# Gated convolution, two gated feed-forward layers and windowed attention on 1024 tokens

A Trainium2 kernel in Tile, and a series of changes to it. Each change is traced through the code, then its result is given.

The kernel keeps the activations as eight `X` tiles of 128 channels by 1024 tokens and runs a convolution layer, a channel mixer, an attention layer and a second channel mixer. Products on TensorE use operands split into a high and a low F32R part, with three matmuls per piece, and the mixers combine seven block products per two-by-two group of blocks. A `line` object holds the plan: `work` places TensorE pieces one after another in modelled time, and `at` queues the ScalarE, VectorE, GpSimd and DMA steps at chosen times. The attention layer makes keys, values and queries block by block, turns the keys and queries on TensorE, and runs 32 units of scores, softmax with a sink, and values. Most tags have one slot and a few have two, so a new tile waits for the release of the earlier one, and Tile derives the semaphores from the accesses in code order.

## The inputs

The reference program's inputs, by name, type and shape:

~~~text
x: float32 [1, 1024, 1024]
conv_w_in: float32 [1, 1024, 3072]
conv_w: float32 [1, 3, 1024]
conv_w_out: float32 [1, 1024, 1024]
attn_w_qkv: float32 [1, 1024, 1536]
attn_q_gain: float32 [1, 64]
attn_k_gain: float32 [1, 64]
attn_sinks: float32 [1, 16]
attn_w_o: float32 [1, 1024, 1024]
norm_mixer: float32 [2, 1024]
norm_ffn: float32 [2, 1024]
ffn_w_gate_up: float32 [2, 1024, 5632]
ffn_w_down: float32 [2, 2816, 1024]
~~~

## The kernel

This version passes the check below. Parts that the changes do not touch are left out, as marked.

~~~python
import heapq
from collections import deque
from contextlib import ExitStack
from types import SimpleNamespace
import concourse.bass as bass
import concourse.tile as tile
from concourse import mybir
from concourse._compat import with_exitstack
F32 = mybir.dt.float32
F32R = mybir.dt.float32r
AF = mybir.ActivationFunctionType
ALU = mybir.AluOpType
P = 128
D = 1024
T = 1024
NK = D // P
NB = T // P
HD = 64
NH = 16
DFF = 2816
NF = DFF // P
NCONV = 3
EPS = 1e-6
MASKED = -1e30
NKV = 4
SLOPES = [2.0 ** (-8.0 * (h + 1) / NH) for h in range(NH)]
QUAD = NH // NKV
C_GAIN = 0
C_CONV = C_GAIN + 4 * NK
C_SINK = C_CONV + NCONV * NK
C_QG = C_SINK + NH
C_KG = C_QG + 1
C_ONES = C_KG + 1
C_ID = C_ONES + 1
C_OWN = C_ID + P
C_END = C_OWN + P
WARM = 9
KINDS = 7
SUMS = {2: 3, 3: 0, 5: 2, 6: 1}
GROUP = 4
HALF = T // 2
RING = 8
PAIRS = NF // 2
SLOTS = (PAIRS + 1) // 2
MM = 0.2265
LEAD = 13.0
@with_exitstack
def trunk_kernel(ctx: ExitStack, tc: tile.TileContext, xT, small, table, w_in, w_out, w_kv, w_q, w_o, w_gu, w_dn, out):
    nc = tc.nc
    sb = ctx.enter_context(tc.tile_pool(name="sb", bufs=1))
    pm = ctx.enter_context(tc.tile_pool(name="pm", bufs=1, space=bass.MemoryType.PSUM))
    dve, act, pool, pe = nc.vector, nc.scalar, nc.gpsimd, nc.tensor
    uid = [0]
    acc_tags = deque(f"acc{i}" for i in range(4))
    def slot(tag, shape=(P, D), dtype=F32, bufs=1):
        uid[0] += 1
        return sb.tile(list(shape), dtype, tag=tag, name=f"{tag}_{uid[0]}", bufs=bufs)
    def pair_slot(tag):
        return slot(tag, (P, 2, D), F32R)
    def bank(tag):
        uid[0] += 1
        if tag == "acc":
            tag = acc_tags[0]
            acc_tags.rotate(-1)
        return pm.tile([P, 512], F32, tag=tag, name=f"{tag}_{uid[0]}", bufs=1)
    def plain(ap):
        return ap.bitcast(F32)
    class Weights:
        def __init__(self, tags=None):
            self.tags = tags
            self.raw = slot(tags[0]) if tags else slot("WR", bufs=2)
            self.hi = self.lo = None
        def alloc(self):
            if self.tags:
                self.hi, self.lo = (slot(t, dtype=F32R) for t in self.tags[1:])
                return
            self.hi = slot("WH", dtype=F32R, bufs=2)
            self.lo = slot("WL", dtype=F32R, bufs=2)
        def load(self, src, k0, n):
            c = slice(k0 * P, (k0 + n) * P)
            nc.sync.dma_start(self.raw[:, c].rearrange("p (k c) -> p k c", c=P), src)
# ... lines 82 to 102 left out
    SPARE = ("P0", "P1")
    class Acc:
        def __init__(self, tags=("acc", "acc")):
            self.parts = [(bank(tags[h]), slice(h * 512, h * 512 + 512)) for h in range(len(tags))]
        def half(self, h):
            return self.parts[h][0]
    def product_step(ps, w, xs, k, first, last):
# ... lines 110 to 119 left out
        yield
    def product(ps, w, operands, n=None):
        n = n or len(operands)
        for k in range(n):
            yield from product_step(ps, w, operands[k], k, k == 0, k == n - 1)
    def product_by_halves(ps, w, operands, n, chunk):
        i = 0
        for k0 in range(0, n, chunk):
            for h in (0, 1):
                c = slice(h * 512, h * 512 + 512)
                if k0 == 0:
                    ps.parts.append((bank("acc"), c))
                for k in range(k0, k0 + chunk):
                    kc = slice(k * P, (k + 1) * P)
                    for j, (wp, xp) in enumerate(((w.hi, 0), (w.hi, 1), (w.lo, 0))):
                        pe.matmul(
                            ps.half(h),
                            wp[:, kc],
                            operands[k][:, xp, c],
                            start=k == 0 and j == 0,
                            stop=k == n - 1 and j == 2,
                        )
                        if i % 2:
                            yield
                        i += 1
    def run(gen):
        for _ in gen:
            pass
    def times(out_t, ps, in1):
        for src, c in ps.parts:
            dve.tensor_tensor(out_t[:, c], src, in1[:, c], ALU.mult)
    cst = slot("cst", (P, C_END))
    nc.scalar.dma_start(cst[:, :C_SINK], small[:, :C_SINK])
    for tag in [f"XS{k}" for k in range(NK)] + [f"A{k}" for k in range(6)]:
        pair_slot(tag)
    for tag in ("WR", "WH", "WL"):
        slot(tag, bufs=2)
    for tag in [f"G{k}" for k in range(12)]:
        slot(tag, (P, D + 8) if tag == "G2" else (P, D))
    for tag in ("s0", "s1"):
        slot(tag, (P, HALF))
    X = [slot(f"X{k}") for k in range(NK)]
    ident = cst[:, C_ID : C_ID + P]
    ones = cst[:, C_ONES : C_ONES + 1]
    own = cst[:, C_OWN : C_OWN + P].bitcast(mybir.dt.int32)
    state = {}
    def finish_x(stage, m, first, hi_eng=act, ss_eng=pool, parts=1):
        g = cst[:, C_GAIN + stage * NK + m : C_GAIN + stage * NK + m + 1]
        if first:
            state["xs"] = {}
        xs = pair_slot(f"XS{m}")
        state["xs"][m] = xs
        cs = [slice(i * D // parts, (i + 1) * D // parts) for i in range(parts)]
        for c in cs:
            if hi_eng is act:
                act.activation(xs[:, 0, c], X[m][:, c], AF.Copy, scale=g)
            else:
                hi_eng.tensor_scalar(xs[:, 0, c], X[m][:, c], g, None, ALU.mult)
        for c in cs:
            dve.scalar_tensor_tensor(xs[:, 1, c], X[m][:, c], g, plain(xs[:, 0, c]), ALU.mult, ALU.subtract)
        if first:
            state["ss"] = slot("G1")
# ... lines 182 to 229 left out
    def add_x(m, ps):
        for src, c in ps.parts:
            dve.tensor_tensor(X[m][:, c], src, X[m][:, c], ALU.add)
# ... lines 233 to 237 left out
    def issue_behind(op, other, reason):
        info = mybir.DependencyInfo(mybir.DependencyClass.NoSync, mybir.DependencyReason.DATA)
        tc.add_manual_dep(op.ins, other.ins.name, info, reason=reason)
    def conv_layer():
# ... lines 242 to 245 left out
        def load_b(k, n):
            wb.load_pairs(w_in[0], k, n)
        def load_parts(k, n):
            load_b(k, n)
            wx.load_pairs(w_in[2 * NK], k, n)
            wc.load_pairs(w_in[NK], k, n)
        def load_x(k, c=slice(0, D)):
            nc.sync.dma_start(X[k][:, c], xT[k * P : (k + 1) * P, c])
        act.preload_act_table_set("natural_log_exp_and_others")
# ... lines 255 to 341 left out
            def copy(i):
                if not it:
                    it["x"] = slot(tag)
                act.copy(it["x"][:, halves[i]], ps.half(i))
# ... lines 346 to 353 left out
        def t_sum(out_, a, b):
            dve.tensor_tensor(out_(), a(), b(), ALU.subtract)
        def part(p, odd, h):
            return lambda: X[2 * p + odd][:, halves[h]]
        def t2(p):
            def get():
                if p // 2 not in T2:
                    T2[p // 2] = slot("WL", (P, 2, HALF), bufs=2)
                return T2[p // 2][:, p % 2]
# ... lines 363 to 394 left out
        Y = {}
# ... lines 396 to 410 left out
        def gate(j, h, src):
            c = halves[h]
            dve.tensor_tensor(Y[j][:, c], src(), Y[j][:, c], ALU.mult)
# ... lines 414 to 432 left out
            def sa(i):
                return units[u, "sa"][:, halves[i]]
            def add(x):
                dve.tensor_tensor(x(), get(), x(), ALU.add)
            s3 = lambda: units[u, "s3"]
            flat = lambda: units[u, "sa"]
            def c22():
                dve.tensor_tensor(s3(), units[u, "b"], s3(), ALU.add)
            if k == 0:
                def f():
                    units[u, "sa"] = slot(sa_tags[u])
                    act.copy(sa(0), get())
# ... lines 445 to 455 left out
                def f():
                    units[u, "s3"] = slot(f"s{u % 2}", (P, HALF))
                    act.copy(s3(), get())
# ... lines 459 to 505 left out
            def load1():
                units[u, "w1"] = slot("WR", (P, 2, 4 * P), bufs=2)
                nc.sync.dma_start(units[u, "w1"], srcs[0])
            def load2():
                units[u, "w2"] = slot("WH", (P, 2, 4 * P), bufs=2)
                nc.sync.dma_start(units[u, "w2"], srcs[1])
# ... lines 512 to 539 left out
        R = {}
        def back(name, tag, t):
            def load():
                R[name] = slot(tag)
                nc.sync.dma_start(R[name], kept[name])
            def mult(h):
                dve.tensor_tensor(R[name][:, halves[h]], R[name][:, halves[h]], rows[h], ALU.mult)
# ... lines 547 to 549 left out
        def gate_back(j, name):
            dve.tensor_tensor(Y[j], R[name], Y[j], ALU.mult)
# ... lines 552 to 571 left out
        def load_again(m, t):
            def load():
                X[m] = slot(f"X{m}")
                load_x(m)
# ... lines 576 to 627 left out
        def at(self, t, f, *args):
            self.n += 1
            heapq.heappush(self.heap, (t, self.n, f, args))
        def work(self, n, f, *args):
            self.parts.append((self.end, f, args))
            self.end += n * MM
# ... lines 634 to 642 left out
    def sums_of(a11, a12, a21, a22, s2, s3, s1, s4):
# ... lines 644 to 648 left out
        ]
    def weight_sums(dst, w1, w2, j0, n, raw_tag, sum_tag, line=None, t=0.0):
        c = slice(j0 * P, (j0 + n) * P)
        it = {}
        def load():
            raw = slot(raw_tag, (P, 2, 2, 2 * P), bufs=2 if raw_tag == "WL" else 1)[:, :, :, 0 : n * P]
            nc.sync.dma_start(raw[:, 0], w1[:, :, c])
            nc.sync.dma_start(raw[:, 1], w2[:, :, c])
            it["raw"] = raw
# ... lines 658 to 662 left out
        def store():
            nc.gpsimd.dma_start(dst[:, :, c].rearrange("s p c -> p s c"), it["s"])
# ... lines 665 to 686 left out
    def store_sums(it, dst):
        nc.gpsimd.dma_start(dst.rearrange("s p c -> p s c"), it["raw"].rearrange("p w e c -> p (w e) c"))
    def split_steps(out_hi, out_lo, raw, lo_eng=dve):
        return (
            lambda: act.copy(out_hi, raw),
            lambda: lo_eng.tensor_tensor(out_lo, raw, plain(out_hi), ALU.subtract),
        )
    def scheme(line, ring_tags):
# ... lines 695 to 710 left out
        def ring_room():
            tag = ring.popleft()
            return slot(tag, (P, 2, 4 * P), F32R), tag
# ... lines 714 to 719 left out
        def split_granule(it, raw_of, n, room, t, lo_eng=dve):
            def hi():
                w, it["tag"] = room()
                it["w"] = w
                raw = raw_of()
                it["steps"] = split_steps(w[:, 0, 0 : n * P], w[:, 1, 0 : n * P], raw, lo_eng)
                it["steps"][0]()
            at(t, hi)
            at(t + 0.8, lambda: it["steps"][1]())
        def granule_work(it, n, ops_of, j, bank_of, start, stop):
            for e in range(n):
                def three(e=e):
                    w = it["w"]
                    x = ops_of()[(j + e) // 2][:, (j + e) % 2]
                    ps = bank_of()
                    c = slice(e * P, (e + 1) * P)
                    pe.matmul(ps, w[:, 0, c], x[:, 0, :], start=start and e == 0, stop=False, skip_group_check=True)
                    pe.matmul(ps, w[:, 0, c], x[:, 1, :], start=False, stop=False, skip_group_check=True)
                    last = stop and e == n - 1
                    pe.matmul(ps, w[:, 1, c], x[:, 0, :], start=False, stop=last, skip_group_check=True)
                line.work(3, three)
        def ring_granule(n, ops_of, j, bank_of, start, stop, src=None, raw_of=None, room=None, split=True, lo_eng=dve):
            it = {}
            t = line.end
# ... lines 744 to 751 left out
            return it
        def bank_at(u, name, tag):
            def get():
                if (u, name) not in units:
                    units[u, name] = bank(tag)
                return units[u, name]
            return get
# ... lines 759 to 769 left out
    def operands_of(line, slots):
        B = {k: [] for k in range(KINDS)}
        def put(k, p, src, t, lo_eng=dve):
            it = {}
            def hi():
                if not B[k]:
                    B[k] = [slot(tag, (P, 2, 2, HALF), F32R) for tag in slots[k]]
                o = B[k][p // 2][:, p % 2]
                it["steps"] = split_steps(o[:, 0, :], o[:, 1, :], src(), lo_eng)
                it["steps"][0]()
            line.at(t, hi)
            line.at(t + 0.9, lambda: it["steps"][1]())
        return B, put
    def channel_mixer(layer, next_stage, src_of, operands, raw_tags, extra_tags, slots, line, lead_in):
        at = line.at
        n_op = NK
        tail = n_op * 3 * MM
        unit = 12 * MM
        tools = scheme(line, [f"G{(3 + i) % RING}" for i in range(RING)])
        units, rooms, ring, ring_room = tools.units, tools.rooms, tools.ring, tools.ring_room
        load_raw, split_granule, granule_work = tools.load_raw, tools.split_granule, tools.granule_work
        ring_granule, bank_at = tools.ring_granule, tools.bank_at
        def tail_weights(m, t):
            it = {}
            c = slice(0, n_op * P)
            def load():
                it["w"] = Weights()
                it["w"].load(src_of(m), 0, n_op)
            def hi():
                it["w"].alloc()
                it["steps"] = split_steps(it["w"].hi[:, c], it["w"].lo[:, c], it["w"].raw[:, c])
                it["steps"][0]()
            at(t - 14.0, load)
            at(t - 5.2, hi)
            at(t - 4.2, lambda: it["steps"][1]())
            return lambda: (it["w"].hi, it["w"].lo)
        tails = {}
        def tail_part(h, m, ks):
            c = slice(h * HALF, h * HALF + HALF)
            if (h, m) not in tails:
                tag = f"P{m % 2}" if layer and h == 0 else "acc"
                tails[h, m] = tail_weights(m, line.end), bank_at(("tail", h, m), "x", tag)
            w, get = tails[h, m]
            for k in ks:
                def three(k=k):
                    hi, lo = w()
                    xs = operands[k]
                    ps = get()
                    kc = slice(k * P, (k + 1) * P)
                    pe.matmul(ps, hi[:, kc], xs[:, 0, c], start=k == 0, stop=False, skip_group_check=True)
                    pe.matmul(ps, hi[:, kc], xs[:, 1, c], start=False, stop=False, skip_group_check=True)
                    pe.matmul(ps, lo[:, kc], xs[:, 0, c], start=False, stop=k == n_op - 1, skip_group_check=True)
                line.work(3, three)
        def tail_item(h, m, k0=0):
            c = slice(h * HALF, h * HALF + HALF)
            tail_part(h, m, range(k0, n_op))
            get = tails[h, m][1]
            t = line.end
            def square():
                if layer and h == 0 and m == 0:
                    units["sq"] = slot("A2", (P, 3, HALF))
                if m == 0:
                    state["ss", h] = units["sq"][:, 2] if layer and h == 0 else slot(f"s{h}", (P, HALF))
                    act.activation(state["ss", h], X[m][:, c], AF.Square)
                else:
                    if layer and h == 0:
                        units["sq", h, m] = units["sq"][:, m % 2]
                    else:
                        units["sq", h, m] = slot(f"G{10 + m % 2}", (P, HALF))
                    act.activation(units["sq", h, m], X[m][:, c], AF.Square)
            at(t + 0.05, lambda: dve.tensor_tensor(X[m][:, c], get(), X[m][:, c], ALU.add))
            at(t + 0.8, square)
            at(t + 0.9, lambda: nc.gpsimd.dma_start(xres[m][:, c], X[m][:, c]))
            if m:
                at(t + 1.6, lambda: dve.tensor_tensor(state["ss", h], state["ss", h], units["sq", h, m], ALU.add))
        B, put = operands_of(line, slots)
        def half_chain(h, t):
            v = {}
            def mean():
                v["ps"] = bank("P3")
                ss = state["ss", h]
                for b in range(4):
                    pe.matmul(v["ps"][:, b : b + 1], ss[:, b * P : (b + 1) * P], ones, start=True, stop=True)
            def guess():
                v["m"] = slot("hr_m", (P, NB, 2), bufs=2)[:, 0:4, 0]
                v["r"] = slot("hr_t", (P, NB, 2), bufs=2)[:, 0:4, 0]
                dve.tensor_scalar(v["m"], v["ps"][:, 0:4], 1.0 / D, EPS, ALU.mult, ALU.add)
                rsqrt(v["r"], v["m"], (P, 4))
# ... lines 858 to 882 left out
        early = {(k, u): {} for k in range(3 if whole else 2) for u in range(GROUP)}
        extra_rooms = rooms(extra_tags) if whole else None
        pairs = [{} for u in range(GROUP)]
        def first_raw(u, k):
            if k < 2:
                return pairs[u]["raw"][:, 0, k]
            return pairs[u]["raw"][:, 1, 1]
        def load_first(u):
            if u % 2 == 0:
                pairs[u]["both"] = slot(raw_tags[u // 2], (P, 2, 2, 4 * P))
            pairs[u]["raw"] = pairs[u - u % 2]["both"][:, u % 2 : u % 2 + 1]
            nc.sync.dma_start(pairs[u]["raw"][:, 0], w_gu[layer, u])
        for u in range(GROUP):
            if whole:
                t = (origin + 4.0, origin + 12.0, begin1 + 1.0, begin1 + 8.0)[u]
                at(t, load_pair, pairs[u], raw_tags[u], w_gu[layer, u], w_gu[layer, NF + u])
                ts = (t + 8.0, t + 10.0, t + 18.0)
                at(t + 12.0, sums_in_place, pairs[u], 0)
                at(t + 14.0, sums_in_place, pairs[u], 2)
                at(t + 15.5, store_sums, pairs[u], first_sums[layer][u])
            else:
                at(begin1 + (1.0, 2.0, 6.5, 7.5)[u], load_first, u)
                ts = [begin1 + 8 * tail * f for f in (0.28 + 0.14 * u, 0.35 + 0.14 * u)]
            for k in range(len(ts)):
                split_granule(early[k, u], lambda u=u, k=k: first_raw(u, k), 4, extra_rooms[u] if k == 2 else ring_room, ts[k])
        half_chain(0, begin1)
        pace = 1.2 if tail > 3.5 else 1.1
        t = begin1 + 6.2
        for odd in (0, 1):
            if odd and whole:
                t = begin1 + 28.0
            for p in range(4):
                at(t, scale, 0, 2 * p + odd)
# ... lines 916 to 920 left out
        def t_lo(p):
            return X[2 * p][:, lo_half], X[2 * p][:, hi_half], X[2 * p + 1][:, lo_half], X[2 * p + 1][:, hi_half]
        def sum_t1(p):
            b11, b12, b21, b22 = t_lo(p)
            dve.tensor_tensor(b11, b12, b11, ALU.subtract)
# ... lines 926 to 930 left out
        def sum_t3(p):
            b11, b12, b21, b22 = t_lo(p)
            dve.tensor_tensor(b12, b22, b12, ALU.subtract)
        def sum_t4(p):
            b11, b12, b21, b22 = t_lo(p)
            dve.tensor_tensor(b21, b21, T2[p // 2][:, p % 2], ALU.subtract)
# ... lines 937 to 958 left out
        H = {}
        def silu(x):
            state["silu"] = act.activation(x, x, AF.Silu)
# ... lines 962 to 985 left out
            def sa(i):
                return units[u, "sa"][:, i]
            if k == 0:
                def f():
                    units[u, "sa"] = slot(f"G{8 + u % 4}", (P, 2, HALF))
                    act.copy(sa(0), get())
# ... lines 992 to 997 left out
            def c22():
                dve.tensor_tensor(units[u, "s3"], units[u, "b"], units[u, "s3"], ALU.add)
# ... lines 1000 to 1010 left out
                def f():
                    H[u] = slot(("X4", "X6", "X1", "X3")[u % 4])
                    dve.tensor_tensor(H[u][:, lo_half], get(), sa(0), ALU.mult)
                def g():
                    nc.gpsimd.dma_start(hidden[layer][u // 4][u % 2, u // 2 % 2], H[u][:, lo_half])
# ... lines 1016 to 1030 left out
                    def g():
                        dve.tensor_tensor(tt["a"][:, 1], H[u][:, hi_half], H[u - 1][:, hi_half], ALU.subtract)
                        dve.tensor_tensor(tt["b"][:, 0], H[u][:, lo_half], tt["a"][:, 0], ALU.subtract)
# ... lines 1034 to 1040 left out
        def bank_tag(u, k):
            return "acc" if k in (0, 2, 3, 4) else f"P{u % 2}" if k == 1 or u < 2 else "acc"
# ... lines 1043 to 1047 left out
            def load1():
                units[u, "w1"] = slot("WR", (P, 2, 4 * P), bufs=2)
                nc.sync.dma_start(units[u, "w1"], w_gu[layer, u])
            def load2():
                units[u, "w2"] = slot("WH", (P, 2, 4 * P), bufs=2)
                nc.sync.dma_start(units[u, "w2"], w_gu[layer, NF + u])
# ... lines 1054 to 1068 left out
        HB = {k: {} for k in range(KINDS)}
        xs = {}
        def next_operand(m, h, t):
            c = slice(h * HALF, h * HALF + HALF)
            def hi():
# ... lines 1074 to 1076 left out
                act.activation(xs[m][:, 0, c], X[m][:, c], AF.Copy, scale=g)
            def lo():
                g = cst[:, C_GAIN + next_stage * NK + m : C_GAIN + next_stage * NK + m + 1]
                dve.scalar_tensor_tensor(xs[m][:, 1, c], X[m][:, c], g, plain(xs[m][:, 0, c]), ALU.mult, ALU.subtract)
# ... lines 1081 to 1152 left out
        def load_hidden(k, i, t, t_split):
            n = min(2, PAIRS - 2 * i)
            it = {}
            def load():
                it["tag"] = staging.popleft()
                it["raw"] = slot(it["tag"], (P, 2, HALF))[:, 0:n]
                nc.sync.dma_start(it["raw"], hidden[layer][i][k, 0:n].rearrange("j p c -> p j c"))
            def hi():
                o = HB[k][i] = slot(slots2[k][i], (P, 2, 2, HALF), F32R)
                it["steps"] = split_steps(o[:, 0:n, 0, :], o[:, 0:n, 1, :], it["raw"])
                it["steps"][0]()
            def lo():
                it["steps"][1]()
                staging.append(it["tag"])
# ... lines 1167 to 1175 left out
        def load_x(m):
            X[m] = slot(f"X{m}")
            nc.sync.dma_start(X[m], xres[m])
# ... lines 1179 to 1184 left out
        for k in range(1, KINDS):
            if k == KINDS - 1 and next_stage is not None:
                t = line.end
                for i, (m, h) in enumerate([(m, 0) for m in range(NK)] + [(m, 1) for m in range(1, NK, 2)]):
                    next_operand(m, h, t + 0.5 + 2.0 * i)
            for u in range(GROUP):
                down_product(u, k, [0, 1, 2])
        if layer == 0:
            for i in range(2 * GROUP):
                u = i // 2
                weight_sums(
                    first_sums[1][u], w_gu[1, u], w_gu[1, NF + u], 2 * (i % 2), 2, "WL", "WL", line, begin + 20.0 + 12.0 * i
                )
        return SimpleNamespace(xs=xs, ring=ring, begin=begin)
    def attention_layer(line, mixer):
        at = line.at
        xs = mixer.xs
        end0 = line.end
        small_mm = 0.42
        small_turn = 0.42
        def prepare():
            act.preload_act_table_set("natural_log_exp_and_others")
            sinks = cst[:, C_SINK : C_SINK + NH]
            dve.tensor_scalar(sinks, sinks, -1.0, None, ALU.mult)
            state["qkg"] = slot("qkg", (P, 1))
            dve.scalar_tensor_tensor(
                state["qkg"], cst[:, C_QG : C_QG + 1], -1.0 / HD**0.5, cst[:, C_KG : C_KG + 1], ALU.mult, ALU.mult
            )
        at(end0 - 24.0, prepare)
        tok = {}
        def token_r(h):
            c = slice(h * 4, h * 4 + 4)
            if h == 0:
                tok["r"], tok["m"], tok["eps"] = slot("r", (P, NB)), slot("rs_m", (P, NB)), slot("eps_r", (P, NB))
            token_mean(h, tok["m"][:, c])
            rsqrt(tok["r"][:, c], tok["m"][:, c], (P, 4))
            dve.tensor_scalar(tok["eps"][:, c], tok["m"][:, c], EPS, None, ALU.mult)
        at(end0 - 9.0, token_r, 0)
        at(end0 + 4.5, token_r, 1)
        WKV, WQ = {}, {}
        raw = {}
        def load_kv(j):
            raw["kv", j] = slot(f"G{8 + j}", (P, 2, 2 * NKV * HD))
            nc.sync.dma_start(raw["kv", j], w_kv[:, 2 * j : 2 * j + 2, :])
# ... lines 1229 to 1238 left out
        def load_q(k):
            raw["q", k] = slot(mixer.ring.popleft())
            nc.sync.dma_start(raw["q", k], w_q[:, k, :])
# ... lines 1242 to 1250 left out
            def hi():
                it["s"] = f(k)
                it["s"][0]()
# ... lines 1254 to 1260 left out
            at(end0 + t, load_q, k)
        for k, t in enumerate((-2.0, -0.9, 0.2, 1.9, 3.9, 5.2, 6.6, 8.2)):
            split_at(end0 + t, split_q, k, 1.2)
        room = {}
        def load_table():
            room["T"] = slot("A5", (P, NH, P))
            nc.sync.dma_start(room["T"], table.rearrange("p (h c) -> p h c", c=P))
        at(end0 + 0.3, load_table)
        kv_ps, q_ps = {}, {}
        product_tags = deque(("P0", "P1", "P2"))
        def product_bank():
            tag = product_tags.popleft()
            product_tags.append(tag)
            return bank(tag)
        def piece(ps_of, b, k, w):
            def three():
                ps = ps_of()
                x = xs[k]
                t = slice(b * P, (b + 1) * P)
                hi, lo = w()
                pe.matmul(ps, x[:, 0, t], hi, start=k == 0, stop=False)
                pe.matmul(ps, x[:, 0, t], lo, start=False, stop=False)
                pe.matmul(ps, x[:, 1, t], hi, start=False, stop=k == NK - 1)
            line.work(3, three)
        def get_bank(d, key):
            def get():
                if key not in d:
                    d[key] = product_bank()
                return d[key]
            return get
        def kv_piece(b, k):
            piece(get_bank(kv_ps, b), b, k, lambda: (WKV[k][:, 0], WKV[k][:, 1]))
        def q_piece(m, k):
            c = slice((m % 2) * HALF, (m % 2 + 1) * HALF)
            piece(get_bank(q_ps, m), m // 2, k, lambda: (WQ[k][0][:, c], WQ[k][1][:, c]))
        def mean_rows(d, b, n):
            d["m"] = slot("at_m", (P, 8), bufs=2)[:, 0:n]
            dve.tensor_scalar(d["m"], d["ss"], 1.0 / HD, tok["eps"][:, b : b + 1], ALU.mult, ALU.add)
        def log_rows(d, n):
            d["y"] = slot("at_y", (P, 8), bufs=2)[:, 0:n]
            act.activation(d["y"], d["m"], AF.Ln)
        def guess_rows(d):
            act.activation(d["y"], d["y"], AF.Exp, scale=-0.5)
        def newton_rows(d, n):
# ... lines 1305 to 1308 left out
        KV = {}
        def side_room(i):
            if "side" not in room:
                room["side"] = slot("G11", (P, 2, QUAD * P))
            return room["side"][:, i]
        def kd_room():
            return side_room(0).rearrange("p (g e d) -> p g e d", e=2, d=HD)
        def scratch():
            return side_room(1)[:, 0 : NKV * HD].rearrange("p (g d) -> p g d", d=HD)
# ... lines 1318 to 1325 left out
        def kv_heads(b, h):
            return kv_ps[b][:, h * 256 : h * 256 + 256].rearrange("p (g d) -> p g d", d=HD)
        def kv_square(b):
            KV[b] = {}
            sq = KV[b]["sq"] = kv_heads(b, 1)
            act.activation(sq, kv_heads(b, 0), AF.Square)
        def kv_v_hi(b):
            act.activation(v_room(b)[:, :, 0, :], kv_heads(b, 1), AF.Copy, scale=tok["r"][:, b : b + 1])
        def kv_v_lo(b):
            v = v_room(b)
            dve.scalar_tensor_tensor(
                v[:, :, 1, :], kv_heads(b, 1), tok["r"][:, b : b + 1], plain(v[:, :, 0, :]), ALU.mult, ALU.subtract
            )
        def kv_sum(b):
            KV[b]["ss"] = slot("at_s", (P, 8), bufs=2)[:, 0:NKV]
            dve.tensor_reduce(KV[b]["ss"], KV[b]["sq"], mybir.AxisListType.X, ALU.add)
            mean_rows(KV[b], b, NKV)
        def kv_guess(b):
            log_rows(KV[b], NKV)
            guess_rows(KV[b])
        def kv_scale(b):
            newton_rows(KV[b], NKV)
            y = KV[b]["y"].unsqueeze(2).to_broadcast([P, NKV, HD])
            for e in (0, 1):
                dve.tensor_tensor(kd_room()[:, :, e, :], kv_heads(b, 0), y, ALU.mult)
        def key_rooms(c):
            if "kz" not in room:
                room["kz"] = [slot(f"G{6 + i}", (P, 2, 2, 2, P), F32R) for i in (0, 1)]
            return room["kz"][c]
        KT = {}
        def key_turn(b, c):
            ps = KT[b, c] = bank("P3")
            for g in (0, 1):
                k = kd_room()[:, 2 * c + g].rearrange("p e d -> p (e d)")
                pe.transpose(ps[:, g * P : (g + 1) * P], k, ident)
        def key_hi(b, c):
            ps = KT[b, c][:, 0 : 2 * P].rearrange("p (g j) -> p g j", j=P)
            act.activation(key_rooms(c)[:, :, 0, b % 2, :], ps, AF.Copy, scale=state["qkg"])
        def key_lo(b, c):
            ps = KT.pop((b, c))[:, 0 : 2 * P].rearrange("p (g j) -> p g j", j=P)
            kz = key_rooms(c)
            dve.scalar_tensor_tensor(
                kz[:, :, 1, b % 2, :], ps, state["qkg"], plain(kz[:, :, 0, b % 2, :]), ALU.mult, ALU.subtract
            )
        def dv_sum(b):
            d, v, w = scratch(), plain(v_room(b)), plain(v_room(b - 1))
            pool.tensor_tensor(d, v[:, :, 0, :], w[:, :, 0, :], ALU.subtract)
            pool.tensor_tensor(d, d, v[:, :, 1, :], ALU.add)
            pool.tensor_tensor(d, d, w[:, :, 1, :], ALU.subtract)
        def dv_hi(b):
            act.copy(dv_room(b)[:, :, 0, :], scratch())
        def dv_lo(b):
            d = dv_room(b)
            pool.tensor_tensor(d[:, :, 1, :], scratch(), plain(d)[:, :, 0, :], ALU.subtract)
        QC, Q = {}, {}
        def q_heads(m):
            return q_ps[m].rearrange("p (h d) -> p h d", d=HD)
        def q_square(m):
            QC[m] = {"x": slot("s0", (P, 8, HD))}
            act.activation(QC[m]["x"], q_heads(m), AF.Square)
        def q_sum(m):
            QC[m]["ss"] = slot("at_s", (P, 8), bufs=2)
            dve.tensor_reduce(QC[m]["ss"], QC[m]["x"], mybir.AxisListType.X, ALU.add)
            mean_rows(QC[m], m // 2, 8)
        def q_guess(m):
            log_rows(QC[m], 8)
            guess_rows(QC[m])
        def q_newton(m):
            newton_rows(QC[m], 8)
        def q_scale(m):
            QC[m]["q"] = slot("s0", (P, 8, HD))
            dve.tensor_tensor(QC[m]["q"], q_heads(m), QC[m]["y"].unsqueeze(2).to_broadcast([P, 8, HD]), ALU.mult)
        def q_hi(m):
            QC[m]["split"] = slot("G3", (P, 8, 2, HD))
            QC[m]["r"] = QC[m]["split"].bitcast(F32R)
            act.copy(QC[m]["r"][:, :, 0, :], QC[m]["q"])
        def q_lo(m):
            s = QC[m]["split"]
            pool.tensor_tensor(s[:, :, 1, :], QC[m]["q"], s[:, :, 0, :], ALU.subtract)
        def q_turn(m, g):
            ps = QC[m]["ps"] = bank("P3")
            s = QC[m]["split"]
            for i in range(QUAD):
                pe.transpose(ps[:, i * P : (i + 1) * P], s[:, QUAD * g + i].rearrange("p e d -> p (e d)"), ident)
        def q_keep(m, g):
            if g == 0:
                Q[m] = slot(f"G{4 + m % 2}", (P, 2, QUAD * P), F32R)
            act.copy(Q[m][:, g], QC[m]["ps"])
        S = {}
        sc_tags = [acc_tags[0], acc_tags[1]]
        pt_tag, pv_tag = acc_tags[2], acc_tags[3]
        NU = 2 * 2 * NB
        def parts(u):
            n, g = u // 2, u % 2
            return n // 2, n % 2, g
        def e_room(u):
            if "E" not in room:
                room["E"] = slot("G2", (P, D + 8))[:, 0 : 2 * QUAD * (P + 1)].rearrange(
                    "p (i h c) -> p i h c", i=2, h=QUAD
                )
            return room["E"][:, u % 2]
        def scores(u):
            b, c, g = parts(u)
            kz = key_rooms(c)[:, g]
            S[u] = {"ps": [bank(t) for t in sc_tags]}
            for i in range(QUAD):
                q = Q[2 * b + c][:, g, i * P : (i + 1) * P]
                ps = S[u]["ps"][i // 2][:, (i % 2) * 256 : (i % 2) * 256 + 256]
# ... lines 1434 to 1443 left out
        def merge(u, j):
            o, p = logits(u, j)
            dve.copy_predicated(p, own.unsqueeze(1).to_broadcast([P, 2, P]), o)
# ... lines 1447 to 1456 left out
        def blank(u):
            e = e_room(u)[:, :, 0:P]
            pool.affine_select(e, e, [[0, QUAD], [-1, P]], ALU.is_ge, -MASKED, 0, 1)
        def least(u):
            S[u]["mx"] = slot("at_x", (P, QUAD), bufs=2)
            dve.tensor_reduce(S[u]["mx"], e_room(u), mybir.AxisListType.X, ALU.min)
# ... lines 1463 to 1469 left out
        def inverse(u):
            dve.reciprocal(S[u]["den"], S[u]["den"])
        def normal(u):
            e = e_room(u)[:, :, 0:P]
            pool.tensor_tensor(e, e, S[u]["den"].unsqueeze(2).to_broadcast([P, QUAD, P]), ALU.mult)
# ... lines 1475 to 1483 left out
        def turn_hi(u):
            act.copy(turn_rooms()[0][:, 0], S[u]["pt"])
        def turn_lo(u):
            t = turn_rooms()[0]
            dve.tensor_tensor(t[:, 1], S[u]["pt"], plain(t[:, 0]), ALU.subtract)
# ... lines 1489 to 1515 left out
        def o_rows(u):
            g = u % 2
            return o_room(u // 2)[g * HD : (g + 1) * HD, :]
        def o_copy(u):
            act.copy(o_rows(u), S[u]["pv"][0:HD, :])
# ... lines 1521 to 1524 left out
        def o_at(n, i, e):
            b, c = n // 2, n % 2
            return xs[4 * c + i][:, e, b * P : (b + 1) * P]
        def o_hi(n):
            for i in range(QUAD):
                act.copy(o_at(n, i, 0), o_room(n)[:, i * P : (i + 1) * P])
        def o_lo(n):
            for i in range(QUAD):
                pool.tensor_tensor(o_at(n, i, 1), o_room(n)[:, i * P : (i + 1) * P], plain(o_at(n, i, 0)), ALU.subtract)
        def lead_in(tail_part, tail_item):
            for k in range(NK):
                for b in (0, 1):
                    kv_piece(b, k)
            t = line.end
            for b in (0, 1):
                d = t + (-0.6, 0.1)[b]
                at(d, kv_v_hi, b)
                at(d + 0.5, kv_v_lo, b)
                at(d + 1.0, kv_square, b)
                at(d + 1.5, kv_sum, b)
                at(d + 2.2, kv_guess, b)
                at(d + (2.9, 8.2)[b], kv_scale, b)
            def quick(m, t):
                for d, f in (
                    (0.05, q_square),
                    (0.7, q_sum),
                    (1.6, q_guess),
                    (2.3, q_newton),
                    (3.1, q_scale),
                    (3.9, q_hi),
                    (4.6, q_lo),
                ):
                    at(t + d, f, m)
            for k in range(NK):
                q_piece(0, k)
            quick(0, line.end)
            def turn_keys(b, c, t_hi, t_lo):
                line.work(2 * small_turn, key_turn, b, c)
                at(t_hi if t_hi is not None else line.end + 0.05, key_hi, b, c)
                at(t_lo if t_lo is not None else line.end + 0.5, key_lo, b, c)
            def turn_query(m, g, t=None):
                line.work(4 * small_turn, q_turn, m, g)
                at(line.end + 0.05 if t is None else t, q_keep, m, g)
            for k in range(NK):
                q_piece(1, k)
                if k in (1, 2):
                    turn_keys(0, k - 1, None, None)
            quick(1, line.end)
            q_piece(2, 0)
            q_piece(2, 1)
            turn_query(0, 0)
            q_piece(2, 2)
            q_piece(2, 3)
            turn_query(0, 1)
            fill = []
            for n in range(16):
# ... lines 1581 to 1601 left out
            def unit(u, last):
# ... lines 1603 to 1606 left out
                todo = deque(fill[u] if u < NU else [])
                def next_piece():
                    if todo:
                        f, *args = todo.popleft()
                        f(*args)
                    elif u >= NU:
                        tail_piece()
                if u < NU:
# ... lines 1615 to 1620 left out
                        at(e + 0.5 + 0.85 * j, bias, u, j)
                    if b == 0:
                        at(e + 1.5, blank, u)
                    at(e + 1.8, least, u)
                    at(e + 2.65, exponents, u)
                    at(e + 4.75, inverse, u)
                    at(e + 5.0, normal, u)
                    if g == 0:
                        kb = (b, 1) if c == 0 else (b + 1, 0)
                        if 0 < kb[0] < NB:
                            turn_keys(*kb, e + 0.3, e + 2.4)
                if 0 <= u - 2 < NU:
                    pb = (u - 2) // 4
                    line.work(4 if pb else 2, values, u - 2)
                    at(line.end + 0.05, o_copy, u - 2)
                    at(max(line.end + 0.7, s + 3.6), o_add, u - 2)
                    if g == 1:
                        at(s + 6.95, o_hi, n - 1)
                        at(s + 7.9, o_lo, n - 1)
                next_piece()
                if 0 <= u - 1 < NU:
                    line.work(4 * small_turn, turn, u - 1)
                    at(line.end + 0.05, turn_hi, u - 1)
                    at(max(line.end + 0.7, s + 4.2), turn_lo, u - 1)
                    if u - 1 >= 4:
                        at(line.end + 0.75, select, u - 1, 0)
                        at(max(line.end + 1.4, s + 4.95), select, u - 1, 1)
                if u >= NU:
                    for _ in range(6):
                        next_piece()
                    return
                for i in range(5):
                    next_piece()
                    if i == (1 if g == 0 else 0) and n + 1 < 16:
                        turn_query(n + 1, g, s + 5.8)
                if n + 2 < 16 and g == 0:
                    m = n + 2
                    for d, f in (
# ... lines 1659 to 1663 left out
                        (6.8 + 6.2, q_hi),
                        (6.8 + 7.3, q_lo),
                    ):
                        at(s + d, f, m)
                if g == 1 and n < 12 and n % 2:
                    kb = n // 2 + 2
                    for d, f in (
                        (3.57, kv_v_hi),
                        (5.0, kv_v_lo),
                        (5.7, kv_square),
                        (6.1, kv_sum),
                        (6.9, kv_guess),
                        (6.8 + 3.5, kv_scale),
                    ):
                        at(s + d, f, kb)
                if g == 0 and c == 1 and b + 1 < NB:
                    at(s + 3.5, dv_sum, b + 1)
                    at(s + 8.0, dv_hi, b + 1)
                    at(s + 8.4, dv_lo, b + 1)
            def load_again(m):
                X[m] = slot(f"X{m}")
                nc.sync.dma_start(X[m], xmid[m])
            for u in range(NU + 2):
                if u == 27:
                    for m in range(NK):
                        at(line.end + 0.6 * m, load_again, m)
                unit(u, u == NU + 1)
            while tails:
                tail_piece()
            return {(0, m): NK for m in range(NK)}
# ... lines 1694 to 1712 left out
        E = mybir.EngineType
# ... lines 1714 to 1716 left out
def _tiles(w):
    import numpy as np
    k, m = w.shape[0] // P, w.shape[1] // P
    return np.ascontiguousarray(w.reshape(k, P, m, P).transpose(2, 1, 0, 3))
# ... lines 1721 to 1728 left out
    def cols(v):
        return v.reshape(-1, P).T
# ... lines 1731 to 1765 left out
_NAMES = ["xT", "small", "table", "w_in", "w_out", "w_kv", "w_q", "w_o", "w_gu", "w_dn"]
def kernel(**inputs):
# ... lines 1768 to 1772 left out
    args = [
        nc.dram_tensor(f"in_{n}", arrays[n].shape, mybir.dt.from_np(arrays[n].dtype), kind="ExternalInput").ap()
        for n in _NAMES
    ]
    args.append(nc.dram_tensor("out_0", (D, T), F32, kind="ExternalOutput").ap())
# ... lines 1778 to 1782 left out
~~~

## The check

Each version is built for the chip and then run in the instruction-level simulator with its race detector on. The run must end, and the outputs must be finite and agree with the reference within bounds. A version can fail by a data race (a PSUM bank conflict among them), a semaphore race, a deadlock, NaN or inf, wrong values, a read of memory that it has not written, or a refusal by the build. The simulator fills memory that was never written with NaN and refuses most reads of bytes that still belong to an earlier tile. Tile gives a tile its slot at its first write; tiles of one tag take their slots in the order in which the code first writes them, while other ready work may be reordered; a deadlock over slots is found when the kernel is built.

## Change 1, to the kernel above

~~~diff
--- before.py
+++ after.py
@@ -1627,7 +1627,7 @@
                     at(e + 5.0, normal, u)
                     if g == 0:
                         kb = (b, 1) if c == 0 else (b + 1, 0)
-                        if 0 < kb[0] < NB:
+                        if kb[0] < NB:
                             turn_keys(*kb, e + 0.3, e + 2.4)
                 if 0 <= u - 2 < NU:
                     pb = (u - 2) // 4
~~~

The change drops the lower bound on `kb[0]` in `unit`, so `turn_keys(0, 1, ...)` is also issued from the first unit, besides its call in `lead_in`. Two things are to be checked: whether `kd_room` still holds block 0's keys when that added `key_turn` reads it, and whether each `KT[0, 1]` bank in `P3` is read by its own `key_hi` and `key_lo`.

`kd_room` is half of one tile, `room["side"]`, and every `kv_scale(b)` rewrites it. Let t be `line.end` after the `kv_piece` loop. `kv_scale(0)` stands at t + 2.3 and `kv_scale(1)` at t + 8.3; `lead_in` has its `key_turn(0, 1)` between them, at t + 7.66. Unit 0 follows 20 `q_piece` calls of 3 × 0.2265, so it lies past t + 13.5, and `kv_scale(2)` is first queued in unit 3. The added `key_turn(0, 1)` therefore transposes key heads 2 and 3 of block 1.

The banks stay apart. `key_lo(0, 1)` of `lead_in` pops its entry at t + 8.36, the added `key_turn` stores a new `KT[0, 1]`, and its own `key_hi` and `key_lo` take that one from `P3`.

Those two steps write at `b % 2` = 0 of `key_rooms(1)`, over block 0's keys. Units 2 and 3 have b = 0 and c = 1, so `scores` there multiplies block 0's queries with block 1's keys. Everything stays finite, and the attention output is wrong.

Verdict: it gives wrong values.

Result: the version gave wrong values.

~~~text
output 0 (1, 1024, 1024): relative error 2.194e-01 (under 2e-2 is asked for); farthest at (0, 96, 273): 3.7904679775238037 for -0.9174841046333313
~~~

## Change 2, to the kernel above

~~~diff
--- before.py
+++ after.py
@@ -1567,8 +1567,8 @@
                 at(line.end + 0.05 if t is None else t, q_keep, m, g)
             for k in range(NK):
                 q_piece(1, k)
-                if k in (1, 2):
-                    turn_keys(0, k - 1, None, None)
+                if k == 2:
+                    turn_keys(0, 0, None, None)
             quick(1, line.end)
             q_piece(2, 0)
             q_piece(2, 1)
~~~

The change makes `lead_in` call `turn_keys` for block 0 only once, after `q_piece(1, 2)` and with `c` equal to 0. Two things are to be checked: whether block 0's part of `key_rooms(1)` is written before `scores` reads it, and whether `key_turn(0, 0)` reads `kd_room` after `kv_scale(0)` and before `kv_scale(1)` writes it.

Block 0's part of `key_rooms(1)` is the `b % 2` = 0 half of the `G7` tile. Its writers are `key_hi(0, 1)` and `key_lo(0, 1)`, and only `turn_keys(0, 1, ...)` queues them. `lead_in` now passes `c` = 0 alone. In `unit`, unit 0 forms `kb` = (0, 1), and `if 0 < kb[0] < NB:` rejects it. The next even block is 2, whose `turn_keys(2, 1, ...)` comes in unit 8. Units 2 and 3 have b = 0 and c = 1, and `scores` takes `kz = key_rooms(c)[:, g]` there.

So `scores` reads bytes of `G7` that this tile has not yet written. `G7` is among the mixer's ring tags `G{(3 + i) % RING}`, so those bytes still belong to the tag's earlier tile, and the check refuses the read. A chip would compute scores from that stale content.

`key_turn(0, 0)` is in order. With t the `line.end` after the `kv_piece` loop, it follows 11 query pieces of 0.68, at t + 7.47, between `kv_scale(0)` at t + 2.3 and `kv_scale(1)` at t + 8.3.

Verdict: it reads memory that it has not written, or goes out of bounds.

Result: the version read memory that it had not written, or went out of bounds.

~~~text
RuntimeError: Attempt to read data for sbuf tensor G7_1235_8105 (id: 1058) accessed memory that's potentially conflicting with
  - G7_1177_7782 (line 57, id: 1007)
~~~

## Change 3, to the kernel above

~~~diff
--- before.py
+++ after.py
@@ -1538,12 +1538,12 @@
             t = line.end
             for b in (0, 1):
                 d = t + (-0.6, 0.1)[b]
-                at(d, kv_v_hi, b)
-                at(d + 0.5, kv_v_lo, b)
-                at(d + 1.0, kv_square, b)
-                at(d + 1.5, kv_sum, b)
-                at(d + 2.2, kv_guess, b)
-                at(d + (2.9, 8.2)[b], kv_scale, b)
+                at(d, kv_square, b)
+                at(d + 0.4, kv_v_hi, b)
+                at(d + 0.5, kv_sum, b)
+                at(d + 1.2, kv_v_lo, b)
+                at(d + 1.4, kv_guess, b)
+                at(d + 2.2, kv_scale, b)
             def quick(m, t):
                 for d, f in (
                     (0.05, q_square),
~~~

The change reorders the key and value steps of blocks 0 and 1 in `lead_in`, with `kv_square` first and `kv_scale` at `d + 2.2` for both. Two things are to be checked: whether `kv_v_hi` and `kv_v_lo` read `kv_heads(b, 1)` while it holds the values, and whether both block 0 `key_turn` calls read `kd_room` before `kv_scale(1)` writes it.

`kv_heads(b, 1)` is columns 256 to 511 of `kv_ps[b]`, where the product leaves the values. `kv_square(b)` does `sq = KV[b]["sq"] = kv_heads(b, 1)` and writes the squared keys into those same columns. It now stands at d, `kv_v_hi` at d + 0.4 and `kv_v_lo` at d + 1.2. The later reads depend on the earlier write, so both value steps take squared keys. `v_room(0)` and `v_room(1)` receive the scaled squares of the keys, and the values of both blocks are lost.

`kd_room` is one room that each `kv_scale` rewrites. With t the `line.end` after the `kv_piece` loop, d is t − 0.6 and t + 0.1, so `kv_scale(0)` stands at t + 1.6 and `kv_scale(1)` at t + 2.3. `key_turn(0, 0)` follows ten query pieces of 0.68, at t + 6.8, and `key_turn(0, 1)` stands at t + 7.66.

Both turns read block 1's keys as block 0's: a second fault. The lost values come first, at t − 0.6. All numbers stay finite, and the attention output is wrong.

Verdict: it gives wrong values.

Result: the version gave wrong values.

~~~text
output 0 (1, 1024, 1024): relative error 7.976e-01 (under 2e-2 is asked for); farthest at (0, 103, 668): 9.484526634216309 for -3.707368850708008
~~~

## Change 4, to the kernel above

~~~diff
--- before.py
+++ after.py
@@ -1637,7 +1637,8 @@
                     if g == 1:
                         at(s + 6.95, o_hi, n - 1)
                         at(s + 7.9, o_lo, n - 1)
-                next_piece()
+                for _ in range(3 if u == NU else 1):
+                    next_piece()
                 if 0 <= u - 1 < NU:
                     line.work(4 * small_turn, turn, u - 1)
                     at(line.end + 0.05, turn_hi, u - 1)
@@ -1670,9 +1671,9 @@
                     for d, f in (
                         (3.57, kv_v_hi),
                         (5.0, kv_v_lo),
-                        (5.7, kv_square),
-                        (6.1, kv_sum),
-                        (6.9, kv_guess),
+                        (6.0, kv_square),
+                        (6.5, kv_sum),
+                        (7.2, kv_guess),
                         (6.8 + 3.5, kv_scale),
                     ):
                         at(s + d, f, kb)
~~~

The change issues three pieces instead of one before `turn` in unit `NU`, and moves `kv_square`, `kv_sum` and `kv_guess` slightly later. Two things are to be checked: whether the tail pieces moved ahead of `turn` read only `xs` columns that `o_hi` and `o_lo` have already written, and whether the `at_s`, `at_m` and `at_y` tiles outlive their last reads in the new order with the query steps.

The tail pieces of `lead_in` belong to h = 0, as its `return {(0, m): NK for m in range(NK)}` records, and `tail_part` then reads columns 0 to 511, which are blocks 0 to 3. `o_at` places group n in block n // 2, so groups 0 to 7 fill these columns. `o_hi` and `o_lo` for `n - 1` = 7 are queued in unit 17, at s + 6.95 and s + 7.9. Unit `NU` is 32, fifteen units later. `turn(31)` belongs to block 7, so placing two more pieces ahead of it changes nothing that they read.

The key steps keep their order: `kv_v_lo` at 5.0 still precedes `kv_square` at 6.0, which overwrites the value columns; then come 6.5, 7.2 and 10.3. An `at_s` tile is last read by `mean_rows` inside the same sum step. `at_m` and `at_y` live no longer than the scale step. Query chains cannot overlap there: `s0` has one slot, so `q_square` of the next group waits for `q_lo`. Key chains are four units apart. At most one query and one key tile are live, and each tag has two slots.

Verdict: it passes the check.

Result: the version passed the check.
